# A change to a kernel

A Trainium2 kernel in raw Bass. Each change is traced through the code before it is run; then its result is given, and at the end why.

## The inputs

From the reference program:

~~~python
D_MODEL = 1024
BATCH = 1
SEQ = 512
DEPTH = 1
GRID_W = 64
CTX_LEN = 256
ATTN_HEADS = 4
ATTN_QK_DIM = 64
ATTN_V_DIM = 2 * ATTN_QK_DIM
ATTN_WIDTH = ATTN_HEADS * ATTN_V_DIM
QKV_WIDTH = 3 * ATTN_WIDTH
AXIS_DIM = ATTN_QK_DIM // 2
ROPE_THETA = 10000.0
Q_BLOCK = 128
POOL_WIDTH = D_MODEL - ATTN_WIDTH
POOL_WINDOWS = (2, 4, 8, 16)
N_POOL_GROUPS = len(POOL_WINDOWS)
POOL_GROUP = POOL_WIDTH // N_POOL_GROUPS
IN_WIDTH = QKV_WIDTH + POOL_WIDTH
N_EXPERTS = 64
TOP_K = 8
N_GROUPS = 8
TOPK_GROUPS = 4
EXPERT_DIM = 256
SHARED_DIM = 256
ROUTED_SCALE = 2.5
EXPERT_BLOCK = 256
EPS = 1e-6
kernel_name = "hybrid_diffattn_pool_moe_dit_layer"
_drawn_inputs = setup_inputs
def setup_inputs(seed: int = 0) -> dict:
    key = jax.random.key(seed)
    ks = jax.random.split(key, 32)
    f32 = jnp.float32
    L, D, E, F, FS = DEPTH, D_MODEL, N_EXPERTS, EXPERT_DIM, SHARED_DIM
    def nrm(k, shape, scale=1.0):
        return jax.random.normal(k, shape, f32) * scale
    def gain(k, shape, s=0.05):
        return 1.0 + s * jax.random.normal(k, shape, f32)
    return {
        "x": nrm(ks[0], (BATCH, SEQ, D)),
        "c": nrm(ks[1], (BATCH, D)),
        "ctx": nrm(ks[2], (BATCH, CTX_LEN, D)),
        "c_ctx": nrm(ks[3], (D,)),
        "w_ada": nrm(ks[4], (L, D, 6 * D), D ** -0.5),
        "b_ada": nrm(ks[5], (L, 6 * D), 0.01),
        "g_pre_mix": gain(ks[6], (L, D)),
        "g_post_mix": gain(ks[7], (L, D)),
        "g_pre_ffn": gain(ks[8], (L, D)),
        "g_post_ffn": gain(ks[9], (L, D)),
        "w_in": nrm(ks[10], (L, D, IN_WIDTH), D ** -0.5),
        "lambda_q1": nrm(ks[11], (L, ATTN_QK_DIM), 0.1),
        "lambda_k1": nrm(ks[12], (L, ATTN_QK_DIM), 0.1),
        "lambda_q2": nrm(ks[13], (L, ATTN_QK_DIM), 0.1),
        "lambda_k2": nrm(ks[14], (L, ATTN_QK_DIM), 0.1),
        "g_subln": gain(ks[15], (L, ATTN_V_DIM)),
        "w_pool": nrm(ks[16], (L, N_POOL_GROUPS, POOL_GROUP, POOL_GROUP), POOL_GROUP ** -0.5),
        "b_pool": nrm(ks[17], (L, POOL_WIDTH), 0.01),
        "pool_scale": gain(ks[18], (L, POOL_WIDTH), 0.1),
        "w_out": nrm(ks[19], (L, D, D), D ** -0.5),
        "w_router": nrm(ks[20], (L, D, E), D ** -0.5),
        "router_bias": nrm(ks[21], (L, E), 0.01),
        "w_e_gate": nrm(ks[22], (L, E, D, F), D ** -0.5),
        "w_e_up": nrm(ks[23], (L, E, D, F), D ** -0.5),
        "w_e_down": nrm(ks[24], (L, E, F, D), F ** -0.5),
        "w_sh_gate": nrm(ks[25], (L, D, FS), D ** -0.5),
        "w_sh_up": nrm(ks[26], (L, D, FS), D ** -0.5),
        "w_sh_down": nrm(ks[27], (L, FS, D), FS ** -0.5),
    }
def setup_inputs(seed=0):
    import zlib
    import numpy as np
    out = dict(_drawn_inputs(seed))
    spreads = {}
    factors = {}
    for name, (base, spread) in spreads.items():
        noise = np.random.default_rng([zlib.crc32(name.encode()), seed]).standard_normal(out[name].shape)
        drawn = base * np.exp(spread * noise) if base else spread * noise
        out[name] = __import__('jax').numpy.asarray(drawn.astype(out[name].dtype))
    for name, factor in factors.items():
        out[name] = (out[name] * factor).astype(out[name].dtype)
    return out
~~~

## The kernel

This version passes the check below. Parts that the changes do not touch are left out, as marked.

~~~python
from contextlib import ExitStack
import concourse.bass as bass
import numpy as np
from concourse import mybir
F32 = mybir.dt.float32
F32R = mybir.dt.float32r
I32 = mybir.dt.int32
U32 = mybir.dt.uint32
ALU = mybir.AluOpType
ACT = mybir.ActivationFunctionType
AX = mybir.AxisListType.X
P = 128
D = 1024
KD = D // P
T = 512
NT = T // P
CTX = 256
NC_ = CTX // P
KEYS = CTX + T
NKEY = KEYS // P
HEADS = 4
E = 64
TOPK = 8
F = 256
FJ = F // P
GRID_W = 64
EPS = 1e-6
LAM_INIT = 0.2
SCALE = 64 ** -0.5
ROUTED_SCALE = 2.5
WINDOWS = (2, 4, 8, 16)
FAR = 8192.0
NE = E + 1
SUB = 64
MAXB = 128
CW = KD * F
EW = 3 * CW
IOTA = 128
MAGIC = 12582912.0
PAD = 8
TP = T + 2 * PAD
NB = 6
C_ID = 0
C_EPS = C_ID + P
FIRST = C_EPS + 1
C_TRI = FIRST
C_ONE = C_TRI + P
C_IOTA = C_ONE + P
C_JLT = C_IOTA + IOTA
C_TOK = C_JLT + 64
C_U = C_TOK + NT
C_HALF = C_U + 1
C_LO = C_HALF + 1
C_FAC = C_LO + P
C_QUART = C_FAC + 64
NCONST = C_QUART + 1
# ... lines 57 to 86 left out
def build(nc, a, hbuf, sums, out):
    with ExitStack() as ctx:
        def sb(name, shape, dt=F32):
            return ctx.enter_context(nc.sbuf_tensor(name, shape, dt))
        def sem(name):
            return ctx.enter_context(nc.semaphore(name))
        xres = sb("xres", [P, NT, D])
        cst = sb("cst", [P, NCONST])
# ... lines 95 to 99 left out
        slot_idx = sb("slot_idx", [P, 136], I32)
        gidx = sb("gidx", [P, 2, 2], I32)
        sidx = sb("sidx", [P, 2], I32)
        slot_w = sb("slot_w", [P, 136])
# ... lines 104 to 107 left out
        with ExitStack() as first:
            def sb1(name, shape, dt=F32):
                return first.enter_context(nc.sbuf_tensor(name, shape, dt))
# ... lines 111 to 115 left out
        with ExitStack() as second:
            def sb2(name, shape, dt=F32):
                return second.enter_context(nc.sbuf_tensor(name, shape, dt))
# ... lines 119 to 121 left out
        with ExitStack() as third:
            def sb3(name, shape, dt=F32):
                return third.enter_context(nc.sbuf_tensor(name, shape, dt))
            acc = sb3("acc", [P, 2, NT, D])
            fscr = sb3("fscr", [P, D])
        psum = ctx.enter_context(nc.psum_tensor("psum", [P, 4096], F32))
        pp = [psum[:, 1024 * i:1024 * i + 1024] for i in range(4)]
# ... lines 129 to 145 left out
        pT = heads[:, 5120:7168].rearrange("p (g t) -> p g t", g=4)
        vv = heads[:, 7168:10240].rearrange("p (c n) -> p c n", c=NKEY)
        raw = rows[:, 0:1024].rearrange("p (b t) -> p b t", b=2)
        swp = rows[:, 1024:1536]
# ... lines 150 to 158 left out
        hTt = [r.rearrange("p (k t) -> p k t", k=KD)
               for r in (rope[:, 0:1024], heads[:, 7168:8192], heads[:, 8192:9216], heads[:, 9216:10240])]
        oall = ring[:, 22528:24576].rearrange("p (t h n) -> p t h n", t=NT, h=HEADS)
        poolT = actT[:, 0:2048].rearrange("p (g t) -> p g t", g=4)
        headT = actT[:, 2048:3072].rearrange("p (b h q) -> p b h q", b=2, h=HEADS)
        arow = rows[:, :].rearrange("p (r n) -> p r n", r=4)
        w_r = actT[:, 3072:3584].rearrange("p (k e) -> p k e", k=KD)
        kept = heads[:, 6144:7168]
        sct = kept[:, 0:256].rearrange("p (c e) -> p c e", c=NT)
        selt = kept[:, 256:512].rearrange("p (c e) -> p c e", c=NT)
        rt = heads[:, 0:1280].rearrange("p (s n) -> p s n", s=5)
        m8 = heads[:, 1280:1536]
        tnb = heads[:, 1536:1792]
        lsum = actT[:, 5952:5984].rearrange("p (u s) -> p u s", s=2)
        rl = actT[:, 5984:6016].rearrange("p (u s) -> p u s", s=2)
        ratio = actT[:, 6016:6032]
        nmx = actT[:, 6032:6036].rearrange("p (b s) -> p b s", b=2)
        mx = actT[:, 6104:6108].rearrange("p (b s) -> p b s", b=2)
        gsub8 = actT[:, 6038:6039]
        wk = kept[:, 864:896]
        e8 = kept[:, 896:928]
        posm = kept[:, 512:768].rearrange("p (c e) -> p c e", c=NT)
        p8 = kept[:, 768:800]
        sblk = kept[:, 800:832]
        nslo = kept[:, 832:864]
        pick = [heads[:, 3072 * i:3072 * i + 1024].rearrange("p (k q) -> p k q", k=TOPK) for i in range(2)]
        place2 = [heads[:, 3072 * i + 1024:3072 * i + 3072].rearrange("p (k v b) -> p k v b", k=TOPK, v=2)
                  for i in range(2)]
        weq = heads[:, 3072:5120].rearrange("p (c k e) -> p c k e", c=NT, k=TOPK)
        slot_g = cst[:, C_TRI:C_TRI + 2 * 136].bitcast(I32)
        vraw = rows[:, 1024:1024 + MAXB]
        xT = rows[:, 0:1024].rearrange("p (b k q) -> p b k q", b=2, k=KD)
        ysb = rows[:, 1024:2048].rearrange("p (b n) -> p b n", b=2)
        ysh = [hTt[i].rearrange("p k t -> p (k t)") for i in range(NT - 1)]
        ysh.append(cur_d[:].rearrange("p j n -> p (j n)"))
        sg_sh = rows[:, 2048:2304]
        hmid_sh = rows[:, 2304:2560]
        hT_sh = rows[:, 2560:3072].rearrange("p (b j q) -> p b j q", b=2, j=FJ)
        sg = rows[:, 2048:2176]
# ... lines 198 to 282 left out
        s_hrs = sem("h_rms")
        s_h = sem("h_ready")
        s_htp = sem("h_transposed")
        s_hte0 = sem("hT_evacuated")
        s_lg = sem("router_logits")
        s_lge = sem("router_exponentials")
        s_sel = sem("selection")
        s_e8 = sem("experts_in_order")
        s_wq = sem("scores_of_selected")
        s_wkr = sem("weights_summed")
        s_slo = sem("places_in_block")
        s_pick = sem("place_onehots")
        s_sh_st = [sem(f"shared_rows_stored{i}") for i in range(NT)]
        s_rk = sem("ranks")
        s_bt = sem("block_columns")
        s_btr = sem("block_rows")
        s_tab = sem("block_table")
        s_gi = sem("gather_indices_set")
        s_si = sem("scatter_indices_set")
        s_clr = sem("first_blocks_cleared")
        s_ab = sem("slot_onehots")
        s_tm = sem("slot_table_products")
        s_idx = sem("slot_table_kept")
        s_cgu = sem("gate_up_copied")
        s_cdn = sem("down_copied")
        s_gt = [sem(f"gathered{i}") for i in range(2)]
        s_xte = sem("block_transposed")
        s_raw = sem("slot_tokens_kept")
        s_sel2 = sem("slot_tokens_by_quarter")
        s_gu = sem("gate_up")
# ... lines 313 to 330 left out
        NSMALL = 8
        HALF_ROWS = (4, 6, 7, 9, 11, 12, 14, 16)
        UNITS = NT * HEADS
        OUT_POOL = [(j, n) for j in range(HEADS, KD) for n in range(2)]
        def kp(w, n):
            return w.rearrange("(p k) n -> p k n", k=n)
        @block.sync
        def _(sp):
# ... lines 339 to 381 left out
            def arrived(n):
                sp.wait_ge(s_wl[n % NB], 48 * (n // NB + 1))
                sp.sem_inc(s_w, 1)
# ... lines 385 to 411 left out
            for n in range(NB, NE):
# ... lines 413 to 415 left out
                else:
                    if n == NB + 1:
                        sp.wait_ge(s_tab, 1)
                    sp.wait_ge(s_dn, sp.value_load(ltab[0:1, n - NB - 1:n - NB], min_val=NT + 2, max_val=MAXB + NT + 1))
                load(n)
            for n in range(NE - 2, NE):
# ... lines 422 to 431 left out
        def _(pool):
            pool.wait_ge(s_ad2, 1)
            pool.dma_start(rope[:], a["rope"]).then_inc(s_rot, 16)
            pool.dma_start(cst[:, FIRST:], a["consts"][:, FIRST:]).then_inc(s_small, 16)
            with nc.allow_non_contiguous_dma(reason="three short vectors as columns"):
                pool.dma_start(gsub, a["g_subln"][0].rearrange("(p k) -> p k", k=1)).then_inc(s_small, 16)
# ... lines 438 to 453 left out
            def gather(b, q, set_by):
                pool.wait_ge(s_gi, set_by)
                pool.sem_inc(s_pgo, 1)
                for s in range(2):
                    pool.indirect_dma_start(xg[:, q, 256 * s:256 * s + 256], None, hrows,
                                            bass.IndirectOffsetOnAxis(gidx[:, q, s:s + 1].bitcast(U32), 0),
                                            bounds_check=4 * T - 1, oob_is_err=False).then_inc(s_gt[q], 16)
            def scatter(b, q, first=False):
                pool.wait_ge(s_si, 1 if first else b + 3)
                pool.sem_inc(s_pgo, 1)
                pool.indirect_dma_start(srows[q], bass.IndirectOffsetOnAxis(sidx[:, q:q + 1].bitcast(U32), 0),
                                        ysb[:, q, :], None, bounds_check=2 * T - 1, oob_is_err=False,
                                        compute_op=ALU.add).then_inc(s_scat[q], 16)
            pool.wait_ge(s_poolout, 4)
            pool.memset(xg[:], 0.0).then_inc(s_clr, 1)
            def score_of_selected(t):
                pool.wait_ge(s_e8, t + 1)
                pool.tensor_tensor(weq[:, t], weq[:, t], sct[:, t:t + 1, :].to_broadcast([P, TOPK, E]), ALU.mult)\
                    .then_inc(s_wq, 1)
# ... lines 473 to 504 left out
        def _(act):
            order = [0]
            def then(ins):
                order[0] += 1
                ins.then_inc(s_ca, 1)
                act.wait_ge(s_ca, order[0])
            act.dma_start(c2[:, 0, :], a["c"][0].rearrange("(p k) -> p k", k=KD)).then_inc(s_c, 16)
            act.dma_start(c2[:, 1, :], a["c_ctx"].rearrange("(p k) -> p k", k=KD)).then_inc(s_c, 16)
            act.dma_start(cst[:, 0:FIRST], a["consts"][:, 0:FIRST]).then_inc(s_cst, 16)
            act.dma_start(gcol, a["g_pre_mix"][0].rearrange("(p k) -> p k", k=KD)).then_inc(s_gb, 16)
            act.dma_start(bcol, a["b_ada"][0, 0:2 * D].rearrange("(r p k) -> p r k", r=2, k=KD)).then_inc(s_gb, 16)
# ... lines 516 to 524 left out
            act.wait_ge(s_cst, 16)
            act.activation(rstd, ssq, ACT.Sqrt, scale=1.0 / D, bias=cst[:, C_EPS:C_EPS + 1]).then_inc(s_sq, 1)
            def keep_turned(t):
                act.wait_ge(s_tp, t + 1)
                dst = hcT[:, :, t * P:(t + 1) * P] if t < NC_ else hxT[:, :, (t - NC_) * P:(t - NC_ + 1) * P]
                act.copy(dst, pp[t % 2][:, :].rearrange("p (k t) -> p k t", k=KD)).then_inc(s_tev, 1)
            for t in range(NC_ + NT):
                keep_turned(t)
            for n in range(22):
# ... lines 534 to 545 left out
                if n in HALF_ROWS:
                    k = HALF_ROWS.index(n)
                    act.wait_ge(s_wrow[1], 16 * (k + 1))
                    act.activation(wrow[1], wrow[1], ACT.Copy, scale=sc2[:, k, 0:1]).then_inc(s_pmul, 1)
            act.wait_ge(s_dots, 1)
            then(act.activation(dots, dots, ACT.Exp))
            act.sem_inc(s_sq, 1)
            def exponentials(u, s):
                if s == 0:
                    if u >= 3:
                        act.wait_ge(s_aTp, u - 2)
                    act.wait_ge(s_nmx, u + 1)
                c0 = 2 * KEYS * (u % 2) + KEYS * s
                act.activation(e12[u % 3][:, s, :], psum[:, c0:c0 + KEYS], ACT.Exp, bias=nmx[:, u % 2, s:s + 1],
                               scale=SCALE, accum_out=lsum[:, u, s:s + 1]).then_inc(s_exp, 1)
            def keep_probabilities(u):
                act.wait_ge(s_aTp, u + 1)
                if u >= 2:
                    act.wait_ge(s_o, u - 1)
                act.copy(aT[:, u % 2].rearrange("p (b c) q -> p b (c q)", b=2),
                         pp[3].rearrange("p (b n) -> p b n", b=2)[:, :, 0:KEYS // 2]).then_inc(s_aTe, 1)
            def keep_head_rows(u):
                t, h = divmod(u, HEADS)
                act.wait_ge(s_o, u + 1)
                act.activation(oall[:, t, h, :], pp[3][:, KEYS // 2:512], ACT.Copy, scale=rl[:, u, 0:1])\
                   .then_inc(s_oe, 1)
            def head_squares(u):
                t, h = divmod(u, HEADS)
                act.wait_ge(s_oe, u + 1)
                act.activation(junk[:, (u % 2) * P:(u % 2) * P + P], oall[:, t, h, :], ACT.Square,
                               accum_out=ossq[:, u:u + 1]).then_inc(s_osq, 1)
                if u:
                    act.wait_ge(s_osq, u)
# ... lines 579 to 588 left out
            act.wait_ge(s_osq, UNITS)
            act.activation(orst, ossq, ACT.Sqrt, scale=1.0 / P, bias=cst[:, C_EPS:C_EPS + 1]).then_inc(s_ors, 1)
            def keep_heads_turned(t):
                act.wait_ge(s_oT, t + 1)
                if t >= 2:
                    act.wait_ge(s_y, t - 1)
                act.activation(headT[:, t % 2], pp[2][:, 512 * (t % 2):512 * (t % 2) + 512]
                               .rearrange("p (h q) -> p h q", h=HEADS), ACT.Copy, scale=gsub8).then_inc(s_cat, 1)
            def y_rms(t):
                act.wait_ge(s_y, t + 1)
                then(act.activation(junk, pp[t % 2], ACT.Square, accum_out=yssq[:, t:t + 1]))
                act.activation(yrst[:, t:t + 1], yssq[:, t:t + 1], ACT.Sqrt, scale=1.0 / D,
                               bias=cst[:, C_EPS:C_EPS + 1]).then_inc(s_yrs, 1)
            def h_rms(t):
                act.wait_ge(s_x1, t + 1)
                then(act.activation(junk, xres[:, t, :], ACT.Square, accum_out=hssq[:, t:t + 1]))
                act.activation(hrst[:, t:t + 1], hssq[:, t:t + 1], ACT.Sqrt, scale=1.0 / D,
                               bias=cst[:, C_EPS:C_EPS + 1]).then_inc(s_hrs, 1)
            def keep_h_turned(t):
                act.wait_ge(s_htp, t + 1)
                act.copy(hTt[t], pp[3].rearrange("p (k t) -> p k t", k=KD)).then_inc(s_hte0, 1)
            def logit_exponentials(t):
                act.wait_ge(s_lg, t + 1)
                act.activation(rt[:, 0, t * E:(t + 1) * E], pp[3][:, 0:E], ACT.Exp, scale=-1.0).then_inc(s_lge, 1)
            def table_of(func):
                then(act.activation(vec[:, 188:189], cst[:, C_EPS:C_EPS + 1], func))
            def shared_silu(n):
                act.wait_ge(s_gu, n + 1)
                if n:
                    act.wait_ge(s_hm, n)
                act.activation(sg_sh, pp[2][:, 512 * (n % 2):512 * (n % 2) + F], ACT.Silu).then_inc(s_sil, 1)
            def shared_keep(n):
                act.wait_ge(s_ht, n + 1)
                if n >= 2:
                    act.wait_ge(s_dn, n - 1)
                act.copy(hT_sh[:, n % 2], pp[1][:, 512:512 + F].rearrange("p (j q) -> p j q", j=FJ)).then_inc(s_hte, 1)
            def shared_rows(n):
                act.wait_ge(s_dn, n + 1)
                if n == NT - 1:
                    act.wait_ge(s_sh_st[0], 16)
                act.copy(ysh[n], pp[3 if n == 2 else 0]).then_inc(s_yev, 1)
                act.wait_ge(s_yev, n + 1)
                act.dma_start(sums[0][n * P:(n + 1) * P, :], ysh[n]).then_inc(s_sh_st[n], 16)
            def pick_rows(c):
                if c == 0:
                    act.wait_ge(s_slo, 1)
                if c == 1:
                    act.wait_ge(s_wkr, 2)
                if c >= 2:
                    act.wait_ge(s_tm, c - 1)
                for k in range(TOPK):
                    last = act.activation(pick[c % 2][:, k, :], cst[:, C_LO:C_LO + P], ACT.Abs,
                                          bias=nslo[:, c * TOPK + k:c * TOPK + k + 1], scale=1.0)
                then(last)
                act.activation(pick[c % 2], pick[c % 2], ACT.Relu, bias=cst[:, C_ONE:C_ONE + 1], scale=-1.0)\
                   .then_inc(s_pick, 1)
            def copy_down(b):
                e = act.value_load(tab[0:1, bass.ds(b + 1, 1)], min_val=0, max_val=E - 1)
                act.wait_ge(s_w, e + 2)
                w0 = act.snap(((e + 1) % NB) * EW + 2 * CW)
                w = wring[:, bass.ds(w0, CW)].rearrange("p (j n) -> p j n", j=FJ)
                act.wait_ge(s_sh_st[NT - 1], 16)
                act.copy(cur_d[:], w[:, :, D // 2:]).then_inc(s_cdn, 1)
            def gather_index(b, q):
                act.wait_ge(s_xte, b - 1)
                act.copy(gidx[:, q, :], slot_g[:, bass.ds((b + 1) * 2, 2)]).then_inc(s_gi, 1)
            def scatter_index(b, q):
                act.copy(sidx[:, q:q + 1], slot_idx[:, bass.ds(b + 1, 1)]).then_inc(s_si, 1)
            keep_heads_turned(0)
            keep_heads_turned(1)
# ... lines 659 to 689 left out
            shared_keep(1)
            shared_rows(0)
            pick_rows(0)
            shared_rows(1)
            pick_rows(1)
            shared_keep(2)
            pick_rows(2)
            pick_rows(3)
            shared_silu(3)
            shared_rows(2)
            shared_keep(3)
            shared_rows(3)
            act.wait_ge(s_idx, 2)
            gather_index(2, 0)
            act.wait_ge(s_tab, 1)
            act.sem_inc(s_cdn, 1)
            nb = act.value_load(ntab[0:1, 0:1], min_val=E, max_val=MAXB - 1)
            def keep_y(n, q, scattered):
                act.wait_ge(s_dn, n)
                act.wait_ge(s_scat[q], scattered)
                act.copy(ysb[:, q, :], pp[0][:, 512 * q:512 * q + 512]).then_inc(s_yev, 1)
            with act.Fori(0, nb, 2) as i:
                for q in range(2):
                    act.wait_ge(s_gu, i + (q + NT + 1))
                    act.activation(sg, pp[2][:, 512 * q:512 * q + P], ACT.Silu).then_inc(s_sil, 1)
# ... lines 715 to 722 left out
            for t in range(NT):
                act.wait_ge(s_comb, t + 1)
                then(act.activation(fscr[:], acc[:, 0, t, :], ACT.Square, accum_out=fssq[:, t:t + 1]))
                act.activation(frst[:, t:t + 1], fssq[:, t:t + 1], ACT.Sqrt, scale=1.0 / D,
                               bias=cst[:, C_EPS:C_EPS + 1]).then_inc(s_frs, 1)
        @block.tensor
        def _(pe):
            pe.wait_ge(s_cst, 16)
            pe.wait_ge(s_silc, 1)
            def ada_rows(kk):
                pe.wait_ge(s_wa[kk], 16)
                if kk == 0:
                    pe.wait_ge(s_ad0, 1)
                cols = wa[kk // 2][:, kk % 2, :].rearrange("p (r q h k) -> p r h k q", r=2, h=2, k=4)
                for n in range(4):
                    last = pe.matmul(pp[2][32 * n:32 * n + 2, 0:512].rearrange("s (k q) -> s k q", k=4), sc2[:, kk, :],
                                     cols[:, n // 2, n % 2], start=(kk == 0), stop=(kk == KD - 1))
                return last
            def turn(t):
                pe.wait_ge(s_xn, t + 1)
                if t >= 2:
                    pe.wait_ge(s_tev, t - 1)
                for k in range(KD):
                    turned = pe.transpose(pp[t % 2][:, k * P:(k + 1) * P], xn[:, t % 4, k, :], ident)
                turned.then_inc(s_tp, 1)
# ... lines 748 to 779 left out
            def pool_products():
                pe.wait_ge(s_wpool, 16)
                for g in range(4):
                    pe.wait_ge(s_pd, g + 1)
                    pe.matmul(pp[2 + g // 2][:, 512 * (g % 2):512 * (g % 2) + 512], wpool[:, g, :], pT[:, g, :],
                              start=True, stop=True).then_inc(s_pm, 1)
            def modulation_rows():
                pe.wait_ge(s_small, 16 * NSMALL)
                pe.wait_ge(s_poolout, 4)
                for cc in range(8):
                    if cc % 4 == 0:
                        pe.wait_ge(s_part[cc // 4], KD)
                    if cc >= 2:
                        pe.wait_ge(s_adre, cc - 1)
                    pe.matmul(pp[3][:, 512 * (cc % 2):512 * (cc % 2) + 512], ones, part[:, 512 * cc:512 * cc + 512],
                              start=True, stop=True).then_inc(s_adr, 1)
            def scores(u):
                if u == 0:
# ... lines 798 to 813 left out
            def turn_probabilities(u):
                pe.wait_ge(s_a, u + 1)
                if u:
                    pe.wait_ge(s_aTe, u)
                else:
                    pe.wait_ge(s_adre, 8)
                for c in (3, 4, 5, 0, 1, 2):
                    if c == 0 and u:
                        pe.wait_ge(s_oe, u)
                    o0 = c // 3 * 512 + c % 3 * P
                    last = pe.transpose(pp[3][:, o0:o0 + P], e12[u % 3][:, 0, c * P:(c + 1) * P], ident)
                last.then_inc(s_aTp, 1)
            def attend(u):
                pe.wait_ge(s_aTe, u + 1)
                for c in range(NKEY):
                    last = pe.matmul(pp[3][:, KEYS // 2:512], aT[:, u % 2, c, :],
                                     vv[:, c, u % HEADS * P:(u % HEADS + 1) * P], start=(c == 0), stop=(c == NKEY - 1))
                last.then_inc(s_o, 1)
            def out_pool(t, terms):
                if t >= 2:
                    pe.wait_ge(s_yk, t - 1)
                for j, n in terms:
                    pe.matmul(pp[t % 2][:, 512 * n:512 * n + 512], poolT[:, j - HEADS, t * P:(t + 1) * P],
                              w_out[:, j, 512 * n:512 * n + 512], start=(j == HEADS), stop=False)
            def turn_heads(t):
                if t == 0:
                    pe.wait_ge(s_ors, 1)
                pe.wait_ge(s_on, t + 1)
                if t >= 2:
                    pe.wait_ge(s_cat, t - 1)
                for h in range(HEADS):
                    o0 = 512 * (t % 2) + h * P
                    last = pe.transpose(pp[2][:, o0:o0 + P], oall[:, t, h, :], ident)
                last.then_inc(s_oT, 1)
            def out_heads(t, js):
                pe.wait_ge(s_cat, t + 1)
                for j in js:
                    for n in range(2):
                        last = pe.matmul(pp[t % 2][:, 512 * n:512 * n + 512], headT[:, t % 2, j, :],
                                         w_out[:, j, 512 * n:512 * n + 512], start=False, stop=(j == HEADS - 1))
                if js[-1] == HEADS - 1:
                    last.then_inc(s_y, 1)
            def turn_h(t):
                pe.wait_ge(s_h, t + 1)
                if t:
                    pe.wait_ge(s_lge, t)
                else:
                    pe.wait_ge(s_oe, UNITS)
                for k in range(KD):
                    last = pe.transpose(pp[3][:, k * P:(k + 1) * P],
                                        y1[:, t % 2, k:D:KD], ident)
                last.then_inc(s_htp, 1)
            def logits(t):
                if t == 0:
                    pe.wait_ge(s_wr, 16)
                pe.wait_ge(s_hte0, t + 1)
                for k in range(KD):
                    last = pe.matmul(pp[3][:, 0:E], hTt[t][:, k, :], w_r[:, k, :], start=(k == 0), stop=(k == KD - 1))
                last.then_inc(s_lg, 1)
# ... lines 873 to 909 left out
            def ranks():
                pe.wait_ge(s_sel, NT)
                o = pp[3][:, 0:(NT + 1) * E].rearrange("p (c e) -> p c e", c=NT + 1)
                before = cst[:, C_TRI:C_TRI + P]
                def later(c):
                    return selt[:, c:c + 1, :].to_broadcast([P, NT - c, E])
                pe.matmul(o[:, 0, :], before, selt[:, 0, :], start=True, stop=True)
                pe.matmul(o[:, 1:, :], ones, later(0), start=True, stop=False)
                pe.matmul(o[:, 1:NT, :], before, selt[:, 1:, :], start=False, stop=False)
                for c in range(1, NT):
                    last = pe.matmul(o[:, c + 1:, :], ones, later(c), start=False, stop=(c == NT - 1))
                last.then_inc(s_rk, 1)
            def table_rows():
                pe.wait_ge(s_bt, 1)
                pe.matmul(pp[3][0:1, 512:512 + P], btab[:, 0:1], ident, start=True, stop=True).then_inc(s_btr, 1)
            def slot_table(c):
                pe.wait_ge(s_ab, c + 1)
                pe.wait_ge(s_pick, c + 1)
                for k in range(TOPK):
                    last = pe.matmul(pp[3][:, 0:2 * MAXB], pick[c % 2][:, k, :],
                                     place2[c % 2][:, k].rearrange("p v b -> p (v b)"),
                                     start=(c == 0 and k == 0), stop=(c == NT - 1 and k == TOPK - 1))
                last.then_inc(s_tm, 1)
            def quarters():
                pe.wait_ge(s_raw, 1)
                for s in range(2):
                    for c in range(4):
                        last = pe.matmul(pp[2][32 * c:32 * c + 32, MAXB * s:MAXB * s + MAXB],
                                         cst[:, C_ID + 32 * s:C_ID + 32 * s + 32], vraw, start=True, stop=True)
                last.then_inc(s_sel2, 1)
            def shared_gate_up(n, ks):
                if n == 0:
                    pe.wait_ge(s_w, 1)
                pe.wait_ge(s_hte0, n + 1)
                if n >= 2:
                    pe.wait_ge(s_hm, n - 1)
                o = pp[2][:, 512 * (n % 2):512 * (n % 2) + 512].rearrange("p (s f) -> p s f", s=2)
                w = wring[:, 0:2 * CW].rearrange("p (s k f) -> p s k f", s=2, k=KD)
                for k in ks:
                    last = pe.matmul(o, hTt[n][:, k, :], w[:, :, k, :], start=(k == 0), stop=(k == KD - 1))
                if ks[-1] == KD - 1:
                    last.then_inc(s_gu, 1)
            def shared_hidden(n):
                pe.wait_ge(s_hm, n + 1)
                if n:
                    pe.wait_ge(s_hte, n)
                for j in range(FJ):
                    last = pe.transpose(pp[1][:, 512 + j * P:512 + (j + 1) * P], hmid_sh[:, j * P:(j + 1) * P], ident)
                last.then_inc(s_ht, 1)
            def shared_down(n):
                pe.wait_ge(s_hte, n + 1)
                if n == 2:
                    pe.wait_ge(s_idx, 1)
                elif n:
                    pe.wait_ge(s_yev, min(n, 2))
                o = pp[3 if n == 2 else 0]
                w = wring[:, 2 * CW:3 * CW].rearrange("p (j n) -> p j n", j=FJ)
                for m in range(2):
                    for j in range(FJ):
                        last = pe.matmul(o[:, 512 * m:512 * m + 512], hT_sh[:, n % 2, j, :],
                                         w[:, j, 512 * m:512 * m + 512], start=(j == 0), stop=(j == FJ - 1))
                last.then_inc(s_dn, 1)
            def weights_of(b):
                e = pe.value_load(tab[0:1, bass.ds(b + 1, 1)], min_val=0, max_val=E - 1)
                return e, pe.snap(((e + 1) % NB) * EW)
            def gate_up(q, w0):
                w = wring[:, bass.ds(w0, 2 * CW)].rearrange("p (u k f) -> p u k f", u=2, k=KD)
                for k in range(KD):
                    for g in range(2):
                        last = pe.matmul(pp[2][SUB * g:SUB * g + SUB, 512 * q:512 * q + 2 * P]
                                         .rearrange("p (u f) -> p u f", u=2),
                                         xT[:, q, k, :], cur_g[:, q, :, k, :] if g else w[:, :, k, 0:P],
                                         start=(k == 0), stop=(k == KD - 1))
                last.then_inc(s_gu, 1)
            def down(q, w0):
                for j in range(FJ):
                    for g in range(2):
                        last = pe.matmul(pp[0][SUB * g:SUB * g + SUB, 512 * q:512 * q + 512],
                                         hTb[:, q, SUB * j:SUB * j + SUB],
                                         cur_d[:, j, :] if g else wring[:, bass.ds(w0 + (2 * CW + j * D), 512)],
                                         start=(j == 0), stop=(j == FJ - 1))
                last.then_inc(s_dn, 1)
            def turn_hidden(q):
                pe.transpose(pp[3][:, 512 * q:512 * q + P], hmid, ident).then_inc(s_ht, 1)
# ... lines 994 to 1046 left out
        def _(dve):
            order = [0]
            def then(ins):
                order[0] += 1
                ins.then_inc(s_cd, 1)
                dve.wait_ge(s_cd, order[0])
# ... lines 1053 to 1082 left out
            def add_half_row(k):
                if k == 0:
                    dve.wait_ge(s_brow, 16)
                else:
                    dve.wait_ge(s_part[0], k)
                dve.wait_ge(s_wrow[0], 16 * (k + 1))
                dve.scalar_tensor_tensor(part[:, 0:2048], wrow[0], sc2[:, k, 0:1], part[:, 0:2048],
                                         ALU.mult, ALU.add).then_inc(s_part[0], 1)
# ... lines 1091 to 1151 left out
            def route(t):
# ... lines 1153 to 1175 left out
                def spread(v):
                    return v.rearrange("p (g a) -> p g a", a=1).to_broadcast([P, 8, 8])
# ... lines 1178 to 1187 left out
                dve.tensor_tensor(weq[:, t], msk[:, t:t + 1, :].to_broadcast([P, TOPK, E]),
                                  e8[:, t * TOPK:(t + 1) * TOPK].rearrange("p (k a) -> p k a", a=1)
                                  .to_broadcast([P, TOPK, E]), ALU.is_equal).then_inc(s_e8, 1)
            def score_maxima(u):
                c0 = 2 * KEYS * (u % 2)
                dve.wait_ge(s_sc, u + 1)
                if u >= 2:
                    dve.wait_ge(s_nmx, u - 1)
                then(dve.tensor_reduce(mx[:, u % 2], psum[:, c0:c0 + 2 * KEYS].rearrange("p (s n) -> p s n", s=2), AX, ALU.max))
                dve.tensor_scalar(nmx[:, u % 2], mx[:, u % 2], -SCALE, None, ALU.mult).then_inc(s_nmx, 1)
            def difference(u):
                e = e12[u % 3]
                dve.wait_ge(s_exp, 2 * u + 2)
                then(dve.reciprocal(rl[:, u], lsum[:, u]))
                then(dve.tensor_scalar(ratio[:, u:u + 1], lsum[:, u, 0:1], rl[:, u, 1:2], lam, ALU.mult, ALU.mult))
                dve.scalar_tensor_tensor(e[:, 0, :], e[:, 1, :], ratio[:, u:u + 1], e[:, 0, :],
                                         ALU.mult, ALU.add).then_inc(s_a, 1)
            def normalise_heads(t):
                dve.tensor_tensor(oall[:, t], oall[:, t],
                                  orst[:, t * HEADS:(t + 1) * HEADS].rearrange("p (h a) -> p h a", a=1)
                                  .to_broadcast([P, HEADS, P]), ALU.mult).then_inc(s_on, 1)
            def mix_into_x(t):
                y = y1[:, t % 2, :]
                dve.wait_ge(s_yrs, t + 1)
                if t >= 2:
                    dve.wait_ge(s_hst[t % 2], 16 * (t // 2))
                    dve.wait_ge(s_htp, t - 1)
                then(dve.reciprocal(yrst[:, t:t + 1], yrst[:, t:t + 1]))
                then(dve.scalar_tensor_tensor(y, pp[t % 2], yrst[:, t:t + 1], arow[:, 0], ALU.mult, ALU.mult))
                dve.sem_inc(s_yk, 1)
                dve.tensor_tensor(xres[:, t, :], xres[:, t, :], y, ALU.add).then_inc(s_x1, 1)
            def expert_input(t):
                dve.wait_ge(s_hrs, t + 1)
                then(dve.reciprocal(hrst[:, t:t + 1], hrst[:, t:t + 1]))
                h = y1[:, t % 2, :]
                then(dve.scalar_tensor_tensor(h, xres[:, t, :], hrst[:, t:t + 1], arow[:, 2], ALU.mult, ALU.mult))
                dve.tensor_tensor(h, h, arow[:, 1], ALU.add).then_inc(s_h, 1)
# ... lines 1225 to 1236 left out
            then(dve.memset(slot_w[:], 2 * FAR))
            dve.tensor_copy(sidx[:], slot_w[:, 0:2]).then_inc(s_si, 1)
            then(dve.tensor_copy(slot_idx[:], slot_w[:]))
            dve.memset(slot_w[:], 0.0)
# ... lines 1241 to 1244 left out
            def shared_mid(n):
                dve.wait_ge(s_sil, n + 1)
                if n:
                    dve.wait_ge(s_ht, n)
                dve.tensor_tensor(hmid_sh, sg_sh, pp[2][:, 512 * (n % 2) + F:512 * (n % 2) + 2 * F], ALU.mult)\
                   .then_inc(s_hm, 1)
# ... lines 1251 to 1264 left out
            def weights_of_selected(t0, t1):
                dve.wait_ge(s_wq, t1)
                dve.tensor_reduce(wk[:, t0 * TOPK:t1 * TOPK], weq[:, t0:t1].rearrange("p c k e -> p (c k) e"), AX,
                                  ALU.add).then_inc(s_wkr, 1)
# ... lines 1269 to 1277 left out
            then(dve.scalar_tensor_tensor(posm, own.rearrange("p (a e) -> p a e", a=1).to_broadcast([P, NT, E]),
                                          float(SUB), pp[3][:, 0:NT * E].rearrange("p (c e) -> p c e", c=NT),
                                          ALU.mult, ALU.add))
            then(dve.scalar_tensor_tensor(posm, posm, 1.0, selt, ALU.add, ALU.mult))
            for c in range(NT):
                last = dve.max(p8[:, c * TOPK:(c + 1) * TOPK], posm[:, c, :])
            then(last)
            then(dve.tensor_scalar(sblk, p8, -(SUB / 2 + 0.5), 1.0 / SUB, ALU.add, ALU.mult))
            then(dve.tensor_scalar(sblk, sblk, MAGIC, None, ALU.add))
            then(dve.tensor_scalar(sblk, sblk, MAGIC, None, ALU.subtract))
            dve.scalar_tensor_tensor(nslo, sblk, float(SUB), p8, ALU.mult, ALU.subtract).then_inc(s_slo, 1)
            weights_of_selected(NT - 1, NT)
            then(dve.tensor_reduce(btab[:, 0:1], done, AX, ALU.add))
            dve.tensor_scalar(btab[:, 0:1], btab[:, 0:1], float(E - 1), None, ALU.min).then_inc(s_bt, 1)
            dve.wait_ge(s_wkr, 2)
            then(dve.tensor_reduce(rsum, wk.rearrange("p (c k) -> p c k", c=NT), AX, ALU.add))
            then(dve.reciprocal(rsum, rsum))
            w4 = wk.rearrange("p (c k) -> p c k", c=NT)
            then(dve.scalar_tensor_tensor(w4, w4, ROUTED_SCALE, rsum.rearrange("p (c a) -> p c a", a=1)
                                          .to_broadcast([P, NT, TOPK]), ALU.mult, ALU.mult))
            def block_table():
                then(dve.tensor_scalar(ltab[0:1, :], cum[0:1, :], float(NT + 1), None, ALU.add))
                then(dve.tensor_copy(ntab[0:1, 0:1], cum[0:1, E - 1:E]))
                dve.wait_ge(s_btr, 1)
                dve.tensor_scalar(tab[0:1, 0:1], ones[0:1, 0:1], 0.0, None, ALU.mult)
                then(dve.tensor_scalar(tab[0:1, P + 1:P + 16], ones[0:1, 0:15], float(E - 1), None, ALU.mult))
                then(dve.tensor_copy(tab[0:1, 1:P + 1], pp[3][0:1, 512:512 + P]))
                dve.sem_inc(s_tab, 1)
            def onehots(c):
                if c >= 2:
                    dve.wait_ge(s_tm, c - 1)
                def col(v, n):
                    return v[:, c * TOPK:(c + 1) * TOPK].rearrange("p (k a) -> p k a", a=1).to_broadcast([P, TOPK, n])
                def row(c0, n):
                    return cst[:, c0:c0 + n].rearrange("p (a n) -> p a n", a=1).to_broadcast([P, TOPK, n])
                b = place2[c % 2]
                then(dve.tensor_tensor(b[:, :, 1, :], row(C_IOTA, MAXB), col(sblk, MAXB), ALU.is_equal))
                then(dve.tensor_scalar(b[:, :, 0, :], b[:, :, 1, :], cst[:, C_TOK + c:C_TOK + c + 1], None, ALU.mult))
                dve.tensor_tensor(b[:, :, 1, :], b[:, :, 1, :], col(wk, MAXB), ALU.mult).then_inc(s_ab, 1)
            onehots(0)
            shared_mid(2)
            onehots(1)
            block_table()
            onehots(2)
            onehots(3)
            dve.wait_ge(s_tm, NT)
            dve.tensor_copy(vraw, pp[3][:, 0:MAXB]).then_inc(s_raw, 1)
            dve.tensor_scalar(slot_idx[:, 1:1 + MAXB], pp[3][:, 0:MAXB], cst[:, C_HALF:C_HALF + 1], None, ALU.add)
            then(dve.tensor_copy(slot_w[:, 0:MAXB], pp[3][:, MAXB:2 * MAXB]))
            dve.sem_inc(s_idx, 1)
            dve.wait_ge(s_sel2, 1)
            tok = pp[2][:, 0:2 * MAXB].rearrange("p (s b) -> p b s", s=2)
            dve.tensor_scalar(gidx[:], tok[:, 0:2, :], 2.0, cst[:, C_QUART:C_QUART + 1], ALU.mult, ALU.add)\
               .then_inc(s_gi, 1)
            dve.tensor_scalar(slot_g[:, 2 + 2 * MAXB:2 * 136], ident[:, 0:14], 0.0, 4 * FAR, ALU.mult, ALU.add)
            then(dve.tensor_scalar(slot_g[:, 2:2 + 2 * MAXB].rearrange("p (b s) -> p b s", s=2), tok, 2.0,
                                   cst[:, C_QUART:C_QUART + 1], ALU.mult, ALU.add))
            dve.sem_inc(s_idx, 1)
            def copy_gate_up(b, q):
                e = dve.value_load(tab[0:1, bass.ds(b + 1, 1)], min_val=0, max_val=E - 1)
                dve.wait_ge(s_w, e + 2)
                w0 = dve.snap(((e + 1) % NB) * EW)
                w = wring[:, bass.ds(w0, 2 * CW)].rearrange("p (u k f) -> p u k f", u=2, k=KD)
                dve.wait_ge(s_sh_st[1 + q], 16)
                dve.tensor_copy(cur_g[:, q], w[:, :, :, P:]).then_inc(s_cgu, 1)
            def turn_block(q, gathered):
                dve.wait_ge(s_gt[q], gathered)
                dve.transpose(xT[:, q].rearrange("p k (s r) -> p s k r", s=2),
                              xg[:, q, :].rearrange("p (s r k) -> p s k r", s=2, k=KD)).then_inc(s_xte, 1)
# ... lines 1347 to 1349 left out
            turn_block(0, 32)
            nb = dve.value_load(ntab[0:1, 0:1], min_val=E, max_val=MAXB - 1)
            with dve.Fori(0, nb, 2) as i:
                for q in range(2):
# ... lines 1354 to 1356 left out
                    dve.wait_ge(s_sil, i + (q + NT + 1))
                    dve.scalar_tensor_tensor(hmid, sg, slot_w[:, bass.ds(i + q, 1)],
                                             pp[2][:, 512 * q + P:512 * q + 2 * P], ALU.mult, ALU.mult)\
                       .then_inc(s_hm, 1)
                    dve.wait_ge(s_ht, i + (q + NT + 2))
                    dve.tensor_copy(hTb[:, q, :], pp[3][:, 512 * q:512 * q + P]).then_inc(s_hte, 1)
            def add_sums(t):
                dve.wait_ge(s_yin[t], 32)
                dve.tensor_tensor(acc[:, 0, t, :], acc[:, 0, t, :], acc[:, 1, t, :], ALU.add).then_inc(s_comb, 1)
            def finish(t):
                y = acc[:, 0, t, :]
                dve.wait_ge(s_frs, t + 1)
                then(dve.reciprocal(frst[:, t:t + 1], frst[:, t:t + 1]))
                then(dve.scalar_tensor_tensor(y, y, frst[:, t:t + 1], arow[:, 3], ALU.mult, ALU.mult))
                dve.tensor_tensor(y, y, xres[:, t, :], ALU.add).then_inc(s_fin, 1)
# ... lines 1372 to 1376 left out
_INS = ["x", "c", "ctx", "c_ctx", "w_ada", "b_ada", "g_pre_mix", "g_post_mix", "g_pre_ffn", "g_post_ffn", "w_in",
        "lambda_q1", "lambda_k1", "lambda_q2", "lambda_k2", "g_subln", "w_pool", "b_pool", "pool_scale", "w_out",
        "w_router", "router_bias", "w_e_gate", "w_e_up", "w_e_down", "w_sh_gate", "w_sh_up", "w_sh_down"]
def kernel(**inputs):
# ... lines 1381 to 1384 left out
    for name in _INS:
        arr = np.ascontiguousarray(inputs[name])
        arrays[f"in_{name}"] = arr
        aps[name] = nc.dram_tensor(f"in_{name}", arr.shape, mybir.dt.from_np(arr.dtype), kind="ExternalInput").ap()
    arrays["in_consts"], arrays["in_rope"] = constants()
    aps["rope"] = nc.dram_tensor("in_rope", (P, 2 * T), F32, kind="ExternalInput").ap()
    aps["consts"] = nc.dram_tensor("in_consts", (P, NCONST), F32, kind="ExternalInput").ap()
    out = nc.dram_tensor("out_y", (1, T, D), F32, kind="ExternalOutput").ap()
    hbuf = nc.dram_tensor("h_rows", (T, D), F32, kind="Internal").ap()
    sums = [nc.dram_tensor(f"expert_sums{i}", (T, D), F32, kind="Internal").ap() for i in range(2)]
# ... lines 1395 to 1398 left out
~~~

## The check

Each version is built for the chip and then run in the instruction-level simulator with its race detector on. The run must end, and the outputs must be finite and agree with the reference within bounds. A version can fail by a data race, a semaphore race, a deadlock, NaN or inf, wrong values, a read of memory that it has not written, or a refusal by the build. The simulator fills memory that was never written with NaN and refuses most reads of bytes that still belong to an earlier tile.

## Change 1, to the kernel above

~~~diff
--- before.py
+++ after.py
@@ -181,8 +181,8 @@
         p8 = kept[:, 768:800]
         sblk = kept[:, 800:832]
         nslo = kept[:, 832:864]
-        pick = [heads[:, 3072 * i:3072 * i + 1024].rearrange("p (k q) -> p k q", k=TOPK) for i in range(2)]
-        place2 = [heads[:, 3072 * i + 1024:3072 * i + 3072].rearrange("p (k v b) -> p k v b", k=TOPK, v=2)
+        pick = [heads[:, 3072 * i:3072 * i + 1024].rearrange("p (v k r) -> p v k r", v=2, k=TOPK) for i in range(2)]
+        place2 = [heads[:, 3072 * i + 1024:3072 * i + 3072].rearrange("p (v k b) -> p v k b", v=2, k=TOPK)
                   for i in range(2)]
         weq = heads[:, 3072:5120].rearrange("p (c k e) -> p c k e", c=NT, k=TOPK)
         slot_g = cst[:, C_TRI:C_TRI + 2 * 136].bitcast(I32)
@@ -637,10 +637,10 @@
                 if c >= 2:
                     act.wait_ge(s_tm, c - 1)
                 for k in range(TOPK):
-                    last = act.activation(pick[c % 2][:, k, :], cst[:, C_LO:C_LO + P], ACT.Abs,
+                    last = act.activation(pick[c % 2][:, 0, k, :], cst[:, C_LO:C_LO + SUB], ACT.Abs,
                                           bias=nslo[:, c * TOPK + k:c * TOPK + k + 1], scale=1.0)
                 then(last)
-                act.activation(pick[c % 2], pick[c % 2], ACT.Relu, bias=cst[:, C_ONE:C_ONE + 1], scale=-1.0)\
+                act.activation(pick[c % 2][:, 0], pick[c % 2][:, 0], ACT.Relu, bias=cst[:, C_ONE:C_ONE + 1], scale=-1.0)\
                    .then_inc(s_pick, 1)
             def copy_down(b):
                 e = act.value_load(tab[0:1, bass.ds(b + 1, 1)], min_val=0, max_val=E - 1)
@@ -699,7 +699,7 @@
             shared_rows(2)
             shared_keep(3)
             shared_rows(3)
-            act.wait_ge(s_idx, 2)
+            act.wait_ge(s_idx, 1)
             gather_index(2, 0)
             act.wait_ge(s_tab, 1)
             act.sem_inc(s_cdn, 1)
@@ -924,14 +924,19 @@
                 pe.matmul(pp[3][0:1, 512:512 + P], btab[:, 0:1], ident, start=True, stop=True).then_inc(s_btr, 1)
             def slot_table(c):
                 pe.wait_ge(s_ab, c + 1)
-                pe.wait_ge(s_pick, c + 1)
+                pe.wait_ge(s_pick, 2 * c + 2)
                 for k in range(TOPK):
-                    last = pe.matmul(pp[3][:, 0:2 * MAXB], pick[c % 2][:, k, :],
-                                     place2[c % 2][:, k].rearrange("p v b -> p (v b)"),
-                                     start=(c == 0 and k == 0), stop=(c == NT - 1 and k == TOPK - 1))
+                    for g in range(2):
+                        last = pe.matmul(pp[3][SUB * g:SUB * g + SUB, 0:MAXB], pick[c % 2][:, 1 - g, k, :],
+                                         place2[c % 2][:, g, k, :], start=(c == 0 and k == 0),
+                                         stop=(c == NT - 1 and k == TOPK - 1))
                 last.then_inc(s_tm, 1)
             def quarters():
                 pe.wait_ge(s_raw, 1)
+                for v in range(2):
+                    for g in range(2):
+                        pe.matmul(pp[2][SUB * g:SUB * g + SUB, MAXB * (2 + v):MAXB * (3 + v)],
+                                  cst[:, C_ID + SUB * v:C_ID + SUB * v + SUB], vraw, start=True, stop=True)
                 for s in range(2):
                     for c in range(4):
                         last = pe.matmul(pp[2][32 * c:32 * c + 32, MAXB * s:MAXB * s + MAXB],
@@ -959,7 +964,7 @@
             def shared_down(n):
                 pe.wait_ge(s_hte, n + 1)
                 if n == 2:
-                    pe.wait_ge(s_idx, 1)
+                    pe.wait_ge(s_raw, 1)
                 elif n:
                     pe.wait_ge(s_yev, min(n, 2))
                 o = pp[3 if n == 2 else 0]
@@ -1311,24 +1316,31 @@
                 def row(c0, n):
                     return cst[:, c0:c0 + n].rearrange("p (a n) -> p a n", a=1).to_broadcast([P, TOPK, n])
                 b = place2[c % 2]
-                then(dve.tensor_tensor(b[:, :, 1, :], row(C_IOTA, MAXB), col(sblk, MAXB), ALU.is_equal))
-                then(dve.tensor_scalar(b[:, :, 0, :], b[:, :, 1, :], cst[:, C_TOK + c:C_TOK + c + 1], None, ALU.mult))
-                dve.tensor_tensor(b[:, :, 1, :], b[:, :, 1, :], col(wk, MAXB), ALU.mult).then_inc(s_ab, 1)
+                then(dve.tensor_tensor(b[:, 0], row(C_IOTA, MAXB), col(sblk, MAXB), ALU.is_equal))
+                dve.tensor_tensor(b[:, 1], b[:, 0], col(wk, MAXB), ALU.mult).then_inc(s_ab, 1)
+            def scaled_picks(c):
+                dve.wait_ge(s_pick, 2 * c + 1)
+                dve.tensor_scalar(pick[c % 2][:, 1], pick[c % 2][:, 0], cst[:, C_TOK + c:C_TOK + c + 1], None, ALU.mult)\
+                   .then_inc(s_pick, 1)
             onehots(0)
+            scaled_picks(0)
             shared_mid(2)
             onehots(1)
+            scaled_picks(1)
             block_table()
             onehots(2)
+            scaled_picks(2)
             onehots(3)
+            scaled_picks(3)
             dve.wait_ge(s_tm, NT)
             dve.tensor_copy(vraw, pp[3][:, 0:MAXB]).then_inc(s_raw, 1)
-            dve.tensor_scalar(slot_idx[:, 1:1 + MAXB], pp[3][:, 0:MAXB], cst[:, C_HALF:C_HALF + 1], None, ALU.add)
-            then(dve.tensor_copy(slot_w[:, 0:MAXB], pp[3][:, MAXB:2 * MAXB]))
-            dve.sem_inc(s_idx, 1)
             dve.wait_ge(s_sel2, 1)
             tok = pp[2][:, 0:2 * MAXB].rearrange("p (s b) -> p b s", s=2)
             dve.tensor_scalar(gidx[:], tok[:, 0:2, :], 2.0, cst[:, C_QUART:C_QUART + 1], ALU.mult, ALU.add)\
                .then_inc(s_gi, 1)
+            dve.tensor_scalar(slot_idx[:, 1:1 + MAXB], pp[2][:, 2 * MAXB:3 * MAXB], cst[:, C_HALF:C_HALF + 1], None,
+                              ALU.add)
+            dve.tensor_copy(slot_w[:, 0:MAXB], pp[2][:, 3 * MAXB:4 * MAXB])
             dve.tensor_scalar(slot_g[:, 2 + 2 * MAXB:2 * 136], ident[:, 0:14], 0.0, 4 * FAR, ALU.mult, ALU.add)
             then(dve.tensor_scalar(slot_g[:, 2:2 + 2 * MAXB].rearrange("p (b s) -> p b s", s=2), tok, 2.0,
                                    cst[:, C_QUART:C_QUART + 1], ALU.mult, ALU.add))
~~~

### Trace

1. Diff, hunk by hunk.
 - `pick` views become (v k r), `place2` views (v k b); same bytes of `heads`.
 - `pick_rows`: ACT writes only `pick[c % 2][:, 0]`, 64 slots per k; one `s_pick` increment as before.
 - ACT's `wait_ge(s_idx, 2)` becomes 1.
 - `slot_table`: waits `s_pick` at `2 * c + 2`; 16 matmuls into PSUM bank 6, split by partition half.
 - `quarters`: four more matmuls into `pp[2]` columns 256..511, bank 4.
 - `shared_down(2)`: waits `s_raw` 1 instead of `s_idx` 1.
 - DVE: `onehots` has two operations; new `scaled_picks(c)` waits `s_pick` at `2 * c + 1` and increments `s_pick`; `slot_idx` and `slot_w` now read bank 4; one `s_idx` increment is gone.

2. Shapes. Each `pick` buffer is 1024 columns = 2*8*64; each `place2` is 2048 = 2*8*128. In `slot_table`, g=0 multiplies `pick[:, 1]` (token-scaled) by `place2[:, 0]` (block one-hot) into partitions 0..63, and g=1 multiplies `pick[:, 0]` by `place2[:, 1]` (weighted) into 64..127. The lhsT is [128, 64], the rhs [128, 128], the output [64, 128]. Both output starts are column-tile positions the Trainium skill's TensorE page allows (0 and 64), and the shapes agree.

3. Do the two groups in bank 6 clear each other's bits? `start` is true at c=0, k=0 for both g. By the Trainium skill's PSUM page, the clear covers the bank times the quadrants written: quadrants 0-1 for g=0, 2-3 for g=1. The accumulations stay separate.

4. Values. `vraw` holds tokens in rows 0..63 and weights in rows 64..127. The old quarter products select identity columns 0..31 and 32..63, hence tokens. The new ones select rows 0..63 (v=0) or 64..127 (v=1) and place them in both halves. `slot_idx` reads `2 * MAXB:3 * MAXB`, the tokens; `slot_w` reads `3 * MAXB:4 * MAXB`, the weights. The contents of the first 64 columns at C_LO are in left-out `constants`; the old form needed each block's 64 slots there too, as `SUB` is 64 and `quarters` used rows 0..63 for tokens.

5. Bank 4 before `quarters`: the last visible user is `shared_mid(2)`, reading columns 256..511. The DVE issues it ahead of the `vraw` copy that increments `s_raw`, and the skill calls the VectorE queue strict FIFO. Between them DVE waits for `s_tm` at NT. PE's own `shared_hidden(2)` waits `s_hm` at 3, though its place on the queue is in the left-out lines. No new fault is visible there. After it, DVE reads bank 4 for `gidx`, `slot_idx`, `slot_w` and `slot_g`, with a `then` on the last, before `turn_block(0, 32)` increments `s_xte`. The wait before the first expert `gate_up` is left out.

6. `shared_down(2)` overwrites banks 6 and 7. The only remaining late read of bank 6 is the `vraw` copy, whose completion is `s_raw`. `block_table` reads bank 7 under a `then` earlier on DVE. The replacement wait covers both.

7. `s_idx` now reaches 1, after the completed `slot_g` write. ACT waits 1 and then reads `slot_g`, and later `slot_idx`. Count matches the printed lines.

8. `s_pick` is now raised by two engines. Call ACT's increments A0..A3 and DVE's D0..D3. The intended order is A0 D0 A1 D1 and so on. Does anything hold A(c+1) behind D(c)?
 - `pick_rows(1)` waits `s_wkr` at 2. That is raised by `weights_of_selected(NT - 1, NT)`, ahead of `onehots(0)`. Between A0 and A1 stands `shared_rows(1)`, waiting `s_dn` at 2, a PE product. Neither depends on D0.
 - PE's `slot_table(0)` waits `s_ab` 1, raised at the end of `onehots(0)`, before `scaled_picks(0)`, and then `s_pick` 2. A0+A1 = 2 meets it with D0 missing, provided `shared_down(1)` stands before `slot_table(0)` on PE. That order is in left-out lines, so this trip alone does not settle it.

9. Middle trip, c=2, where the placement is not needed. `slot_table(2)` waits `s_ab` 3 and `s_pick` 6. Intended set: A0 A1 A2 D0 D1 D2.
 - A3 comes from `pick_rows(3)`, directly after `pick_rows(2)` on ACT; its only wait on another engine is `act.wait_ge(s_tm, 2)`, met when `slot_table(1)` completes.
 - D2 comes from `scaled_picks(2)`, waiting `s_pick` 5, after `onehots(2)`, whose wait is `s_tm` 1. `s_ab` 3 is raised before D2.
 - So A0 A1 A2 A3 D0 D1 = 6 meets the PE wait with D2 outstanding. Neither A3 nor PE's wait is ordered behind D2. Order between two engines' increments exists only through a wait, and none is here.
 PE could then read `pick[0][:, 1]` while DVE is still writing it. With c=1 the similar set is A0 A1 A2 D0 = 4, if `shared_hidden(2)` precedes `slot_table(1)`.

10. DVE's own waits. `scaled_picks(1)` wants 3: D0 is its own earlier increment, so two ACT increments must be present, and ACT raises them in order. `scaled_picks(2)` wants 5 with D0, D1, hence A2. These select the right ACT product. The fault is on PE's wait.

11. Last trip, c=3: the wait is 8, all eight increments, so it is exact. Deadlock: PE gets every value eventually; DVE at `scaled_picks(0)` needs A0, which needs `s_slo` and `shared_rows(0)`. ACT reaches it through `shared_keep(1)`, wanting `s_ht` 2 and so `s_hm` 2, while `shared_mid(2)` is the first one after `scaled_picks(0)`; the mid for n=1 is not in the printed lines but must precede it. No cycle is visible.

12. WAR on `pick[0]`: `pick_rows(2)` waits `s_tm` 1, and D2's write waits for A2, which follows it. `place2` reuse waits `s_tm` in `onehots`. Both hold.

13. Weighing: arithmetic, shapes and PSUM groups look right. The ambiguous `s_pick` wait on PE, proved for c=2 on printed lines, comes first; the possible data race on `pick[:, 1]` is its consequence. The forecast is a semaphore race.

Verdict before the run: it fails with a semaphore race (chance of passing: 5 in 100).

### Result

The version failed with a semaphore race.

~~~text
SemaphoreRace: Activation (I-1639) increments semaphore 191:place_onehots from 2 to 3 and is not ordered after PE (I-2792)'s wait for it >= 2, which can be met by DVE (I-3952) (incremented it to 2) and also by this update: on hardware the wait may pass after either.
~~~

## Trying a fix

Steps 8 and 9 found it: PE's wait for `s_pick` >= 2 is `slot_table(0)`, DVE's D0 took the count to 2, and ACT's A1 takes it from 2 to 3. Each engine needs its own semaphore; `s_ab` already belongs to DVE, so D(c) can signal there.

~~~diff
--- before.py
+++ after.py
@@ -925,5 +925,5 @@
             def slot_table(c):
                 pe.wait_ge(s_ab, c + 1)
-                pe.wait_ge(s_pick, 2 * c + 2)
+                pe.wait_ge(s_pick, c + 1)
                 for k in range(TOPK):
                     for g in range(2):
@@ -1318,9 +1318,9 @@
                 b = place2[c % 2]
                 then(dve.tensor_tensor(b[:, 0], row(C_IOTA, MAXB), col(sblk, MAXB), ALU.is_equal))
-                dve.tensor_tensor(b[:, 1], b[:, 0], col(wk, MAXB), ALU.mult).then_inc(s_ab, 1)
+                then(dve.tensor_tensor(b[:, 1], b[:, 0], col(wk, MAXB), ALU.mult))
             def scaled_picks(c):
-                dve.wait_ge(s_pick, 2 * c + 1)
+                dve.wait_ge(s_pick, c + 1)
                 dve.tensor_scalar(pick[c % 2][:, 1], pick[c % 2][:, 0], cst[:, C_TOK + c:C_TOK + c + 1], None, ALU.mult)\
-                   .then_inc(s_pick, 1)
+                   .then_inc(s_ab, 1)
             onehots(0)
             scaled_picks(0)
~~~

`s_pick` is now raised by ACT alone and `s_ab` by DVE alone. `s_ab` at c + 1 follows the finished `place2`, through `then`, and the scaled picks. `pick_rows(2)` is thereby also held behind DVE's read of `pick[0][:, 0]`. DVE still waits for each ACT product as before. The remaining risks are left-out queue orders, a left-out user of `s_ab`, and a second fault in the bank 4 reads; none is visible. Chance of passing: 86 in 100.

The patched version passed the check.

The pass confirms that the printed counts now suffice and that no left-out use of `s_ab` broke; the patched version was not run on a chip. It cures the fault and keeps the change whole. On DVE a `then` now stands between the weighted product and `scaled_picks`. "Each engine needs its own semaphore" is too strong: ordering ACT's next increment behind PE's wait, or behind the DVE increment that this wait counts, would also do. No other printed place needs mending.

## Why change 1 failed

The rule behind the message: an update that could also meet a wait must be ordered after that wait, or after the increments that the wait counted. Before the change ACT alone raised `s_pick`, so each count named one product. `s_ab` was no protection afterwards, being raised before `scaled_picks`.

A chip would be exposed too (not run): PE could read `pick[c % 2][:, 1]` unwritten by this trip; at c = 2 that is the c = 0 scaling, giving wrong token indices.

The trace in hindsight. Step 8 built the failing set but left it open, because the place of `shared_down(1)` on PE is in left-out lines; step 9 proved the same fault at c = 2 from printed lines. The message settles step 8's doubt. Step 12 looked at `pick[0]` only: in `pick[1]`, `pick_rows(3)` waits for `s_tm` 2, which in step 9's set for c = 1 does not put it behind the read by `scaled_picks(1)`. The patched version closes that too. Steps 5 and 11 leaned on left-out lines, for bank 4 and for the mid of n = 1; the patched version keeps those parts and its pass supports both. The data race named as a consequence is absent there. Deciding steps 8 and 9 hold.

To carry over. When a second engine starts to increment a semaphore that another engine already raises, list for each wait every mix of increments that the program's order allows to reach its number, later ones of the faster engine included, and check that only one mix can reach it and that this mix holds every needed product.
